# A change to a kernel

A Trainium2 kernel in Tile for eight cores. Each change is traced through the code before it is run; then its result is given, and at the end why.

## The inputs

From the reference program:

~~~python
D_MODEL = 1024
BATCH = 1
SEQ = 256
DEPTH = 1
HEAD_DIM = 128
H_DELTA = D_MODEL // HEAD_DIM
DK_DELTA = HEAD_DIM
DV_DELTA = HEAD_DIM
CONV_WIDTH = 4
CHUNK = 64
H_DIFF = D_MODEL // HEAD_DIM
DH_DIFF = HEAD_DIM // 2
DV_DIFF = HEAD_DIM
Q_BLOCK = 128
N_BUCKETS = 32
MAX_DISTANCE = 128
N_EXPERTS = 32
TOP_K = 4
D_FF = D_MODEL
SWIGLU_LIMIT = 7.0
SWIGLU_ALPHA = 1.702
EXPERT_BLOCK = 256
EPS = 1e-6
W_DELTA_QK = H_DELTA * DK_DELTA
W_DELTA_V = H_DELTA * DV_DELTA
W_DIFF_QK = H_DIFF * 2 * DH_DIFF
W_DIFF_V = H_DIFF * DV_DIFF
CONV_CH = 2 * W_DELTA_QK + W_DELTA_V
IN_SPLITS = (W_DELTA_QK, W_DELTA_QK, W_DELTA_V, W_DELTA_V, H_DELTA, H_DELTA,
             W_DIFF_QK, W_DIFF_QK, W_DIFF_V, D_MODEL, D_MODEL)
D_IN = sum(IN_SPLITS)
kernel_name = 'hybrid_gdn_diffattn_moe_block'
_drawn_inputs = setup_float32
def setup_float32(seed: int = 0) -> dict:
    key = jax.random.key(0)
    ks = jax.random.split(key, 24)
    def nrm(k, shape, scale):
        return scale * jax.random.normal(k, shape, jnp.float32)
    dt = jnp.exp(jax.random.uniform(ks[5], (DEPTH, H_DELTA), jnp.float32, math.log(1e-3), math.log(1e-1)))
    return {
        'x': nrm(ks[0], (BATCH, SEQ, D_MODEL), 1.0),
        'g_mix': 1.0 + nrm(ks[1], (DEPTH, D_MODEL), 0.02),
        'w_in': nrm(ks[2], (DEPTH, D_MODEL, D_IN), D_MODEL ** -0.5),
        'b_gate': nrm(ks[3], (DEPTH, 2, D_MODEL), 0.1),
        'conv_w': nrm(ks[4], (DEPTH, CONV_WIDTH, CONV_CH), CONV_WIDTH ** -0.5),
        'a_log': jnp.log(jax.random.uniform(ks[6], (DEPTH, H_DELTA), jnp.float32, 1.0, 16.0)),
        'dt_bias': dt + jnp.log(-jnp.expm1(-dt)),
        'g_delta_out': 1.0 + nrm(ks[7], (DEPTH, DV_DELTA), 0.02),
        'q_norm': 1.0 + nrm(ks[8], (DEPTH, DH_DIFF), 0.02),
        'k_norm': 1.0 + nrm(ks[9], (DEPTH, DH_DIFF), 0.02),
        'lambda_q1': nrm(ks[10], (DEPTH, DH_DIFF), 0.1),
        'lambda_k1': nrm(ks[11], (DEPTH, DH_DIFF), 0.1),
        'lambda_q2': nrm(ks[12], (DEPTH, DH_DIFF), 0.1),
        'lambda_k2': nrm(ks[13], (DEPTH, DH_DIFF), 0.1),
        'g_subln': 1.0 + nrm(ks[14], (DEPTH, DV_DIFF), 0.02),
        'rel_bias': nrm(ks[15], (N_BUCKETS, H_DIFF), 0.5),
        'w_o': nrm(ks[16], (DEPTH, D_MODEL, D_MODEL), D_MODEL ** -0.5),
        'g_ffn': 1.0 + nrm(ks[17], (DEPTH, D_MODEL), 0.02),
        'w_router': nrm(ks[18], (DEPTH, D_MODEL, N_EXPERTS), D_MODEL ** -0.5),
        'b_router': nrm(ks[19], (DEPTH, N_EXPERTS), 0.01),
        'w_up': nrm(ks[20], (DEPTH, N_EXPERTS, D_MODEL, 2 * D_FF), D_MODEL ** -0.5),
        'b_up': nrm(ks[21], (DEPTH, N_EXPERTS, 2 * D_FF), 0.02),
        'w_down': nrm(ks[22], (DEPTH, N_EXPERTS, D_FF, D_MODEL), D_FF ** -0.5),
        'b_down': nrm(ks[23], (DEPTH, N_EXPERTS, D_MODEL), 0.02),
    }
def setup_float32(seed=0):
    import zlib
    import numpy as np
    out = dict(_drawn_inputs(seed))
    spreads = {}
    factors = {'lambda_q1': 5.385, 'b_up': 5.65, 'b_down': 6.483, 'g_delta_out': 3.145}
    for name, (base, spread) in spreads.items():
        noise = np.random.default_rng([zlib.crc32(name.encode()), seed]).standard_normal(out[name].shape)
        drawn = base * np.exp(spread * noise) if base else spread * noise
        out[name] = __import__('jax').numpy.asarray(drawn.astype(out[name].dtype))
    for name, factor in factors.items():
        out[name] = (out[name] * factor).astype(out[name].dtype)
    return out
def setup_inputs():
    return {k: jnp.asarray(v).astype(jnp.bfloat16) for k, v in setup_float32(0).items()}
~~~

## The kernel

This version passes the check below. Parts that the changes do not touch are left out, as marked.

~~~python
from contextlib import ExitStack
import numpy as np
import ml_dtypes
import concourse.bass as bass
from concourse import mybir
BF = mybir.dt.bfloat16
HF = mybir.dt.float16
F32 = mybir.dt.float32
A = mybir.AluOpType
ACT = mybir.ActivationFunctionType
AX = mybir.AxisListType
ET = mybir.EngineType
EPS = 1e-6
ALL = [list(range(8))]
SEQ = ["m", "d", "m", "m", "f", "d", "m", "b", "f", "m", "d", "f", "b", "m", "d", "r", "m",
       "qf", "mfv", "mqvf", "mv", "mqvf", "mfvl", "mqvfg", "mqvlf", "mqgfg", "mqlgf", "mqgfg", "mqgf", "mfgg", "mfgg", "mfgg",
       "mf", "mf", "f", "m"]
CAP = 64
GATE = 27
NWARM = 12
def input_shard_spec():
    a = ("core_a", "core_b", "hbm")
    return {
        "w_up": (None, a, None, None),
        "w_down": (None, a, None, None),
        "b_up": (None, a, None),
        "b_down": (None, a, None),
        "w_o": (None, a, None),
        "a_log": (None, a),
        "dt_bias": (None, a),
        "rel_bias": (None, a),
    }
def _pack(cols):
    off, o = {}, 0
    for k, v in cols.items():
        off[k] = (o, o + v.shape[1])
        o += v.shape[1]
    return np.concatenate([np.asarray(v, np.float32) for v in cols.values()], 1).astype(np.float16), off
def _consts():
# ... lines 40 to 58 left out
    for m in range(256):
        oh[bucket[255 - m], m] = 1
    s4 = np.zeros((4, 4, CAP), np.float32)
    for k in range(4):
        s4[k, k, :] = 1
    bf = ml_dtypes.bfloat16
    return _pack(keep), _pack(mixc), oh.astype(bf), s4.reshape(4, 4 * CAP).astype(bf), np.eye(128).astype(np.float16)
def kernel(tc, ins, outs):
    nc = tc.nc
    V, S, T, G, SP = nc.vector, nc.scalar, nc.tensor, nc.gpsimd, nc.sync
    out = outs[0]
    (ck, koff), (cm, moff), coh, cs4, cid = _consts()
    h_k = nc.inline_tensor(ck, name="cst_k")
    h_m = nc.inline_tensor(cm, name="cst_m")
    h_oh = nc.inline_tensor(coh, name="cst_oh")
    h_s4 = nc.inline_tensor(cs4, name="cst_s4")
    h_id = nc.inline_tensor(cid, name="cst_id")
    pid = nc.partition_id()
    def dep(a, b):
        tc.add_manual_dep(
            a.ins, b.ins.name,
            mybir.DependencyInfo(mybir.DependencyClass.Sync, mybir.DependencyReason.DATA), reason="order")
    with ExitStack() as st:
# ... lines 82 to 85 left out
        def sb(shape, dt, name, tag=None, bufs=None):
            return cur[0].tile(shape, dt, name=name, tag=tag or name, bufs=bufs)
        def x4(shape, dt, name):
            return cp.tile(shape, dt, name=name, tag="x4", bufs=2)
        def big(shape, dt, name):
            return wp.tile(shape, dt, name=name, tag="w")
        def bank(shape, dt, name, tag="b", bufs=8):
            return ps.tile(shape, dt, name=name, tag=tag, bufs=bufs)
        CK = sb([128, ck.shape[1]], HF, "CK")
        ident = sb([128, 128], HF, "ident")
        identb = sb([128, 128], BF, "identb")
        xo = sb([32, 1024], BF, "xo")
        bup = sb([128, 2048], BF, "bup")
        bdn = sb([4, 1024], BF, "bdn")
        s4 = sb([128, 4, CAP], BF, "s4")
        rowT = sb([128, 40], F32, "rowT")
        hgf = sb([128, 8, 128], F32, "hgf")
        hgb = hgf[:].rearrange("p a f -> p (a f)").bitcast(BF).rearrange("p (q t f) -> p q t f", q=4, t=2)
# ... lines 104 to 115 left out
        def ckc(n):
            a, b = koff[n]
            return CK[:, a:b]
        CM = sb([128, cm.shape[1]], HF, "CM")
        def cc(n):
            a, b = moff[n]
            return CM[:, a:b]
        triw = cc("tri")
        x_sb = x4([128, 2, 1024], BF, "x_sb")
        rows = sb([8, 128], BF, "rows")
# ... lines 126 to 130 left out
        wba = sb([128, 8, 16], BF, "wba")
        cw = ins["conv_w"][0]
        chain = []
        def load_wi(i):
            d = SP.dma_start(out=wi[i], in_=w3[:, :, bass.ds(pid * 128 + offs[i], 128)])
            if len(chain) >= 3:
                dep(d, chain[-3])
            chain.append(d)
        rowsC = sb([12, 128], BF, "rowsC")
        adt = sb([128, 2], BF, "adt")
        lmb = sb([128, 4, 64], BF, "lmb")
        rb = sb([32, 1], BF, "rb")
        oh = sb([32, 384], BF, "oh")
        wo = sb([128, 1024], BF, "wo")
        for t in range(2):
            SP.dma_start(out=x_sb[:, t, :], in_=ins["x"][0, t * 128:(t + 1) * 128, :])
        S.dma_start(out=ident[:], in_=h_id[:])
        S.dma_start(out=rows[0:8, :], in_=ins["g_mix"].rearrange("o (k c) -> (o k) c", k=8))
        load_wi(0)
        for g in (1, 0, 2):
            S.dma_start(out=rowsC[4 * g:4 + 4 * g, :], in_=cw[:, bass.ds(pid * 128 + g * 1024, 128)])
        S.preload_act_table_set("natural_log_exp_and_others")
        SP.dma_start(out=wba[:], in_=w3[:, :, 4096:4112])
        G.dma_start(out=adt[:, 0:1], in_=ins["a_log"][:, :].partition_broadcast(128)[:, 0, :])
        G.dma_start(out=adt[:, 1:2], in_=ins["dt_bias"][:, :].partition_broadcast(128)[:, 0, :])
        G.dma_start(out=CM[:], in_=h_m[:])
        G.dma_start(out=rb[:], in_=ins["rel_bias"][:, :])
        load_wi(3)
        G.dma_start(out=oh[:], in_=h_oh[:])
        for i, n in enumerate(["q_norm", "k_norm"]):
            for m in range(2):
                G.dma_start(out=rowsB[8 + i:9 + i, m * 64:(m + 1) * 64], in_=ins[n][:, :])
        G.memset(bup[:], 0.0)
        G.memset(s4[:], 0.0)
        load_wi(4)
        SP.dma_start(out=rowsB[10:12, :], in_=ins["b_gate"][0, :, bass.ds(pid * 128, 128)])
        SP.dma_start(out=rowsB[12:13, :], in_=ins["g_delta_out"][:, :])
        load_wi(1)
        SP.dma_start(out=rowsB[13:14, :], in_=ins["g_subln"][:, :])
        SP.dma_start(out=rowsB[0:8, :], in_=ins["g_ffn"].rearrange("o (k c) -> (o k) c", k=8))
        load_wi(2)
        load_wi(5)
        for i, n in enumerate(["lambda_q1", "lambda_q2", "lambda_k1", "lambda_k2"]):
            (G if i % 2 else SP).dma_start(out=lmb[:, i, :], in_=ins[n][:, :].partition_broadcast(128)[:, 0, :])
        load_wi(6)
        SP.dma_start(out=wr[:], in_=ins["w_router"][0].rearrange("(k p) e -> p k e", p=128))
        load_wi(7)
        for t in range(2):
            SP.dma_start(out=xo[t * 16:(t + 1) * 16, :], in_=ins["x"][0, bass.ds(pid * 16 + t * 128, 16), :])
        load_wi(8)
        SP.dma_start(out=CK[:], in_=h_k[:])
        d = SP.dma_start(out=wo[:], in_=ins["w_o"][0])
        dep(d, chain[-3])
        chain.append(d)
        SP.dma_start(out=br[:], in_=ins["b_router"][:, :].partition_broadcast(32)[:, 0, :])
        SP.dma_start(out=bup[0:4, :], in_=ins["b_up"][0])
        SP.dma_start(out=bdn[:], in_=ins["b_down"][0])
        SP.dma_start(out=s4[0:4].rearrange("k a c -> k (a c)"), in_=h_s4[:])
        sh = {}
        wu = [[[None] * 2 for _ in range(4)] for _ in range(4)]
        wd = [[None] * 4 for _ in range(4)]
        def wpiece(shape, name, i):
            if i < 28 or i >= 36:
                return wp.tile(shape, BF, name=name, tag="w")
            return sh["wp2"].tile(shape, BF, name=name, tag="w2")
        def bulk(e, cuts=()):
            n = 12 * e
            src = ins["w_up"][0, e].rearrange("(h k p) c -> h p k c", p=128, k=4)
            for pr in range(2):
                for kh in range(2):
                    for b in range(2):
# ... lines 202 to 205 left out
                        n += 1
                        d = SP.dma_start(out=w[:], in_=src[kh][:, :, c * 512:(c + 1) * 512])
                        dep(d, chain[-3])
                        chain.append(d)
                        wu[e][c][kh] = w
            for c in range(4):
                w = wpiece([128, 2, 1024], f"wd{e}_{c}", n)
                n += 1
                d = SP.dma_start(out=w[:], in_=ins["w_down"][0, e, c * 256:(c + 1) * 256, :].rearrange("(k p) c -> p k c", p=128))
                dep(d, chain[-3])
                chain.append(d)
                wd[e][c] = w
        def bulk_all(e):
            for _ in bulk(e):
                pass
# ... lines 221 to 223 left out
        xpad = sb([128, 3, 260], HF, "xpad")
        dg = sb([128, 12, 128], HF, "dg")
        qkg = sb([128, 2], F32, "qkg")
        gs8 = sb([128, 1], F32, "gs8")
        hT = x4([128, 8, 256], HF, "hT")
        ss = sb([128, 2], F32, "ss")
        rs = sb([128, 2], F32, "rs")
        rsd = sb([128, 2, 128], F32, "rsd")
        rsb = sb([128, 256], F32, "rsb")
# ... lines 233 to 236 left out
        def f1(name, bufs=5):
            return sb([128, 256], F32, name, tag="f1", bufs=bufs)
        def sig_steps(o, z):
            S.activation(o, z, ACT.Exp, scale=-1.0)
            yield
            S.activation(o, o, ACT.Ln, bias=1.0)
            S.activation(o, o, ACT.Exp, scale=-1.0)
            yield
        def sig(o, z):
            for _ in sig_steps(o, z):
                pass
        def rsq(dst, src, scale):
            S.activation(dst, src, ACT.Ln, bias=epsT[:, 0:1], scale=scale)
            S.activation(dst, dst, ACT.Exp, scale=-0.5)
        def proj(dst, i):
            for k in range(8):
                T.matmul(dst, lhsT=wi[i][:, k, :], rhs=hT[:, k, :], start=(k == 0), stop=(k == 7))
        def conv(g):
            pc = bank([128, 256], F32, f"pc{g}")
            for j in range(4):
                T.matmul(pc[:], lhsT=dg[:, g * 4 + j, :], rhs=xpad[:, g, j:j + 256], start=(j == 0), stop=(j == 3))
            return pc
        def ev(c, dst, src):
            if c == 0:
                V.tensor_copy(dst, src)
            else:
                S.copy(dst, src)
        def main():
            V.memset(epsT[:], EPS)
            V.memset(onesf[:], 1.0)
            V.memset(xpad[:, :, 0:3], 0.0)
            V.memset(ones[:], 1.0)
            V.tensor_copy(identb[:], ident[:])
            V.tensor_copy(idf[:], ident[:])
            pr = bank([128, 8], BF, "pr")
            T.transpose(out=pr[:], in_=rows[:], identity=identb[0:8, 0:8])
            V.tensor_copy(rowT[:, 0:8], pr[:])
            pT = [bank([128, 2, 256], BF, f"pT{kk}") for kk in range(4)]
            for t in range(2):
                for k in range(8):
                    T.transpose(out=pT[k // 2][:, k % 2, t * 128:(t + 1) * 128], in_=x_sb[:, t, k * 128:(k + 1) * 128], identity=identb[:])
                if t == 0:
                    prC = bank([128, 12], BF, "prC")
                    T.transpose(out=prC[:], in_=rowsC[:], identity=identb[0:12, 0:12])
                    V.tensor_copy(rowT[:, 8:20], prC[:])
                    for j in (4, 5, 6, 7):
                        V.tensor_scalar(dg[:, j, :], ident[:], rowT[:, 8 + j:9 + j], None, A.mult)
                    for j in (0, 1, 2, 3, 8, 9, 10, 11):
                        G.tensor_scalar(dg[:, j, :], ident[:], rowT[:, 8 + j:9 + j], None, A.mult)
            for t in range(2):
                S.activation(jk[:], x_sb[:, t, :], ACT.Square, accum_out=ss[:, t:t + 1])
            for k in range(6):
                V.tensor_scalar(hT[:, k, :], pT[k // 2][:, k % 2, :], rowT[:, k:k + 1], None, A.mult)
            rsq(rs[:], ss[:], 1.0 / 1024)
            for t in range(2):
                V.tensor_scalar(rsd[:, t, :], idf[:], rs[:, t:t + 1], None, A.mult)
            V.tensor_scalar(hT[:, 6, :], pT[3][:, 0, :], rowT[:, 6:7], None, A.mult)
            S.activation(hT[:, 7, :], pT[3][:, 1, :], ACT.Copy, scale=rowT[:, 7:8])
            pj = bank([128, 256], F32, "pjk")
            prs = bank([128, 256], F32, "prs")
            for k in range(8):
                T.matmul(pj[:], lhsT=wi[0][:, k, :], rhs=hT[:, k, :], start=(k == 0), stop=(k == 7))
                if k == 5:
                    T.matmul(prs[:], lhsT=onesf[:], rhs=rsd[:].rearrange("p a b -> p (a b)"), start=True, stop=True)
            S.copy(rsb[:], prs[:])
            V.tensor_tensor(xpad[:, 1, 3:259], pj[:], rsb[:], A.mult)
            yield
            pc = conv(1)
            yield
            zk = f1("zk")
            V.tensor_scalar(zk[:], pc[:], -40.0, None, A.max)
            th = f1("thk")
            sig(th[:], zk[:])
            yield
            sk = f1("sk")
# ... lines 312 to 317 left out
            rn = f1("rnk")
            rsq(rn[:], pn[:], 1.0)
            yield
            kn = sb([128, 256], HF, "kn")
# ... lines 322 to 327 left out
            E = sh["E"]
            AT = sb([128, 3, 128], HF, "AT")
# ... lines 330 to 332 left out
            for n in range(3):
                V.tensor_tensor(ATm[:, n], AT[:, 0:3:2, :], cc(f"m{n}").unsqueeze(1).to_broadcast([128, 2, 128]), A.mult)
            for n in range(3, 7):
                G.tensor_tensor(ATm[:, n], AT[:, 0:3:2, :], cc(f"m{n}").unsqueeze(1).to_broadcast([128, 2, 128]), A.mult)
            TTc, Tc = [None, None], [None, None]
            for c in range(2):
                pP = bank([128, 128], F32, f"pP0{c}")
                T.matmul(pP[:], lhsT=ident[:], rhs=ident[:], start=True, stop=False)
                T.matmul(pP[:], lhsT=ATm[:, 0, c, :], rhs=ident[:], start=False, stop=True)
                TTc[c] = sb([128, 128], HF, f"TT0{c}", tag=f"TT{c}", bufs=2)
                V.tensor_tensor(TTc[c][:], ident[:], ATm[:, 0, c, :], A.add)
                Tc[c] = sb([128, 128], HF, f"T0{c}", tag=f"T{c}", bufs=2)
                ev(c, Tc[c][:], pP[:])
            yield
            for n in range(1, 7):
                IP = [None, None]
                for c in range(2):
                    pP = bank([128, 128], F32, f"pP{n}{c}")
                    T.matmul(pP[:], lhsT=ident[:], rhs=ident[:], start=True, stop=False)
                    T.matmul(pP[:], lhsT=ATm[:, n, c, :], rhs=Tc[c][:], start=False, stop=True)
                    IP[c] = sb([128, 128], HF, f"IP{n}{c}", tag=f"IP{c}", bufs=2)
                    ev(c, IP[c][:], pP[:])
                yield
                for c in range(2):
                    p2 = bank([128, 2, 128], F32, f"pT{n}{c}")
                    if n < 6:
                        T.matmul(p2[:, 0, :], lhsT=TTc[c][:], rhs=IP[c][:], start=True, stop=True)
# ... lines 360 to 368 left out
            BT = sb([128, 128], HF, "BT")
# ... lines 370 to 390 left out
            rno = f1("rno")
            rsq(rno[:], pno[:], 1.0 / 128)
            yield
            V.tensor_tensor(og1[:], og1[:], rno[:], A.mult)
            mixT = sb([128, 256], HF, "mixT")
            V.tensor_tensor(mixT[:], og1[:], sh["od"][:], A.add)
            part = x4([128, 2, 1024], HF, "part")
            for t in range(2):
# ... lines 399 to 403 left out
        def decay():
            pba = bank([128, 2, 16], F32, "pba")
            for t in range(2):
                for k in range(8):
                    T.matmul(pba[:, t, :], lhsT=hT[:, k, t * 128:(t + 1) * 128], rhs=wba[:, k, :], start=(k == 0), stop=(k == 7))
            adf = sb([128, 2], F32, "adf")
            V.tensor_copy(adf[:], adt[:])
            ba = sb([128, 2, 2], F32, "ba")
            for t in range(2):
                V.tensor_scalar(ba[:, t, :].unsqueeze(2), pba[:, t].rearrange("p (b h) -> p b h", b=2)[:, :, bass.ds(pid, 1)], rs[:, t:t + 1], None, A.mult)
            beta = sb([128, 2], F32, "beta")
            av = sb([128, 2], F32, "av")
            ab = sb([128, 2], F32, "ab")
            gg = sb([128, 2], F32, "gg")
            ea = sb([128, 1], F32, "ea")
            V.tensor_scalar(av[:], ba[:, :, 1], adf[:, 1:2], None, A.add)
            V.tensor_scalar(beta[:], ba[:, :, 0], -40.0, None, A.max)
            S.activation(ea[:], adf[:, 0:1], ACT.Exp)
            S.activation(ab[:], av[:], ACT.Abs)
            S.activation(ab[:], ab[:], ACT.Exp, scale=-1.0)
            S.activation(ab[:], ab[:], ACT.Ln, bias=1.0)
            yield
            V.scalar_tensor_tensor(gg[:], av[:], 0.0, ab[:], A.max, A.add)
            V.tensor_scalar(gg[:], gg[:], ea[:, 0:1], -1.0, A.mult, A.mult)
            gh = sb([128, 2, 2], HF, "gh")
            V.tensor_copy(gh[:, 0, :], gg[:])
            V.tensor_tensor(gh[:, 1, :], gg[:], gh[:, 0, :], A.subtract)
            gb2 = sb([128, 2, 2, 128], HF, "gb2")
            V.tensor_copy(gb2[:], gh[:].unsqueeze(3).to_broadcast([128, 2, 2, 128]))
            pg = bank([128, 260], F32, "pg")
            for i in range(2):
                T.matmul(pg[:, 0:256], lhsT=gb2[:, i, 0, :], rhs=triw[:], start=(i == 0), stop=False)
                T.matmul(pg[:, 128:256], lhsT=gb2[:, i, 1, :], rhs=triw[:, 0:128], start=False, stop=False)
            for i in range(2):
                T.matmul(pg[:, 256:257], lhsT=triw[:, 0:128], rhs=gh[:, i, 0:1], start=False, stop=False)
                T.matmul(pg[:, 257:258], lhsT=ones[:], rhs=gh[:, i, 0:1], start=False, stop=False)
                T.matmul(pg[:, 257:258], lhsT=triw[:, 0:128], rhs=gh[:, i, 1:2], start=False, stop=(i == 1))
            yield
            gcc = sb([128, 2], F32, "gcc")
            V.tensor_copy(gcc[:], pg[:, 256:258])
            E = sb([128, 3, 128], F32, "E")
            sh["E"] = E
            V.tensor_scalar(E[:, 0:2, :].rearrange("p a b -> p (a b)"), pg[:, 0:256], gcc[:, 0:1], 0.0, A.subtract, A.min)
            V.tensor_scalar(E[:, 2, :], pg[:, 128:256], gcc[:, 1:2], 0.0, A.subtract, A.min)
            S.activation(E[:], E[:], ACT.Exp)
            sig(beta[:], beta[:])
            yield
            V.scalar_tensor_tensor(E[:, 0, :], E[:, 0, :], beta[:, 0:1], triw[:, 0:128], A.mult, A.mult)
            V.tensor_scalar(E[:, 1, :], E[:, 1, :], beta[:, 0:1], None, A.mult)
            V.scalar_tensor_tensor(E[:, 2, :], E[:, 2, :], beta[:, 1:2], triw[:, 0:128], A.mult, A.mult)
            yield
        def qch():
            pjq = bank([128, 256], F32, "pjq")
            proj(pjq[:], 1)
            yield
            V.tensor_tensor(xpad[:, 0, 3:259], pjq[:], rsb[:], A.mult)
            pc = conv(0)
            yield
            z = f1("zq")
            V.tensor_scalar(z[:], pc[:], -40.0, None, A.max)
            th = f1("thq")
            yield from sig_steps(th[:], z[:])
            V.tensor_tensor(th[:], th[:], z[:], A.mult)
            sq = sb([128, 256], BF, "sqq")
            S.activation(sq[:], th[:], ACT.Square)
            yield
            pn = bank([128, 256], F32, "pnq")
            T.matmul(pn[:], lhsT=ones[:], rhs=sq[:], start=True, stop=True)
            rn = f1("rnq")
            rsq(rn[:], pn[:], 1.0)
            yield
            qn = sb([128, 256], HF, "qn")
            V.tensor_tensor(qn[:], th[:], rn[:], A.mult)
            yield
            pkq = bank([128, 3, 128], F32, "pkq")
            kn = sh["kn"]
            T.matmul(pkq[:, 0:2, :], lhsT=kn[:, 0:128], rhs=qn[:], start=True, stop=True)
            T.matmul(pkq[:, 2, :], lhsT=kn[:, 128:256], rhs=qn[:, 128:256], start=True, stop=True)
            yield
            QKT = sb([128, 3, 128], HF, "QKT")
            V.scalar_tensor_tensor(QKT[:], pkq[:], 128 ** -0.5, sh["E"][:], A.mult, A.mult)
            sh["QKT"] = QKT
        def vch():
            pj = bank([128, 256], F32, "pjv")
            proj(pj[:], 2)
            yield
            V.tensor_tensor(xpad[:, 2, 3:259], pj[:], rsb[:], A.mult)
            pc = conv(2)
            yield
            z = f1("zv")
            V.tensor_scalar(z[:], pc[:], -40.0, None, A.max)
            th = f1("thv")
            yield from sig_steps(th[:], z[:])
            sv = sb([128, 256], HF, "sv")
            V.tensor_tensor(sv[:], th[:], z[:], A.mult)
            yield
            v2 = sb([128, 2, 128], HF, "v2")
            nA = sb([128, 128], HF, "nA")
            pv = bank([128, 3, 128], HF, "pv")
            for t in range(2):
                T.transpose(out=pv[:, t, :], in_=sv[:, t * 128:(t + 1) * 128], identity=ident[:])
            T.transpose(out=pv[:, 2, :], in_=sh["AT"][:, 1, :], identity=ident[:])
            yield
            V.tensor_copy(v2[:], pv[:, 0:2, :])
            S.activation(nA[:], pv[:, 2, :], ACT.Copy, scale=-1.0)
            sh["v2"], sh["nA"] = v2, nA
        def rowprep():
            prB = bank([128, 14], BF, "prB")
            T.transpose(out=prB[:], in_=rowsB[:], identity=identb[0:14, 0:14])
            V.tensor_copy(rowT[:, 20:34], prB[:])
            V.tensor_scalar(qkg[:, 0:1], rowT[:, 28:29], 0.125, None, A.mult)
            V.tensor_copy(qkg[:, 1:2], rowT[:, 29:30])
            V.tensor_scalar(gs8[:], rowT[:, 33:34], 0.8, None, A.mult)
            yield
        def bias():
# ... lines 519 to 524 left out
            fd = nc.dram_tensor("fd_scratch", [1, 384], HF)
            fw = G.dma_start(out=fd[:, :], in_=fb[:])
            Hk = sb([128, 256], HF, "Hk")
            fr = G.dma_start(out=Hk[:], in_=bass.AP(fd, 0, [[1, 128], [1, 256]]))
            dep(fr, fw)
            sh["Hk"] = Hk
        def lamb():
            lp = sb([128, 2, 64], F32, "lp")
            ld = sb([128, 2], F32, "ld")
            nlam = sb([128, 1], F32, "nlam")
            sh["nlam"] = nlam
            V.tensor_tensor(lp[:], lmb[:, 0:2, :], lmb[:, 2:4, :], A.mult)
            V.tensor_reduce(ld[:], lp[:], AX.X, A.add)
            yield
            S.activation(ld[:], ld[:], ACT.Exp)
            yield
            V.tensor_scalar(nlam[:], ld[:, 0:1], ld[:, 1:2], 0.2, A.subtract, A.add)
        def diff():
            qkd = sb([128, 2, 256], HF, "qkd")
            qks = sb([128, 2, 256], F32, "qks", tag="f2", bufs=3)
            sqd = sb([128, 2, 256], BF, "sqd")
            rnd = sb([128, 2, 256], F32, "rnd", tag="f2", bufs=3)
            for i, slot in ((1, 3), (0, 4)):
                pd = bank([128, 256], F32, f"pd{i}")
                proj(pd[:], slot)
                yield
                V.tensor_tensor(qks[:, i, :], pd[:], rsb[:], A.mult)
                S.activation(sqd[:, i, :], qks[:, i, :], ACT.Square)
                yield
                pnd = bank([128, 256], F32, f"pnd{i}")
                T.matmul(pnd[:], lhsT=cc("bd"), rhs=sqd[:, i, :], start=True, stop=True)
                rsq(rnd[:, i, :], pnd[:], 1.0 / 64)
                yield
                V.scalar_tensor_tensor(qkd[:, i, :], qks[:, i, :], qkg[:, i:i + 1], rnd[:, i, :], A.mult, A.mult)
            Hk = sh["Hk"]
            mx = sb([128, 2, 2], F32, "mx")
            zs = sb([128, 2, 2], F32, "zs")
            P1 = sb([128, 2, 384], F32, "P1")
            vd = sb([128, 2, 128], HF, "vd")
            for m in range(2):
# ... lines 565 to 568 left out
                T.matmul(pS[:, 0:128], lhsT=qkd[ms, 0, 0:128], rhs=qkd[ms, 1, 0:128], start=False, stop=False)
                T.matmul(pS[:, 128:384], lhsT=qkd[ms, 0, 128:256], rhs=qkd[ms, 1, :], start=False, stop=True)
                yield
                for t, sl in enumerate([slice(0, 128), slice(128, 384)]):
                    V.tensor_reduce(mx[:, m, t:t + 1], pS[:, sl], AX.X, A.max, negate=True)
                yield
                for t, sl in enumerate([slice(0, 128), slice(128, 384)]):
                    S.activation(P1[:, m, sl], pS[:, sl], ACT.Exp, bias=mx[:, m, t:t + 1], accum_out=zs[:, m, t:t + 1])
            pvd = bank([128, 2, 128], F32, "pvd")
            for t in range(2):
                for k in range(8):
                    T.matmul(pvd[:, t, :], lhsT=hT[:, k, t * 128:(t + 1) * 128], rhs=wi[5][:, k, :], start=(k == 0), stop=(k == 7))
            yield
            for t in range(2):
                V.tensor_scalar(vd[:, t, :], pvd[:, t, :], rs[:, t:t + 1], None, A.mult)
            V.reciprocal(zs[:], zs[:])
            V.tensor_scalar(zs[:, 1, :], zs[:, 1, :], sh["nlam"][:, 0:1], -1.0, A.mult, A.mult)
            yield
            at = sb([128, 384], HF, "at")
            for t, sl in enumerate([slice(0, 128), slice(128, 384)]):
                G.tensor_scalar(P1[:, 1, sl], P1[:, 1, sl], zs[:, 1, t:t + 1], None, A.mult)
            yield
            for t, sl in enumerate([slice(0, 128), slice(128, 384)]):
                V.scalar_tensor_tensor(at[:, sl], P1[:, 0, sl], zs[:, 0, t:t + 1], P1[:, 1, sl], A.mult, A.add)
            yield
            pat = bank([128, 3, 128], HF, "pat")
            for i in range(3):
                T.transpose(out=pat[:, i, :], in_=at[:, i * 128:(i + 1) * 128], identity=ident[:])
            yield
            atT = sb([128, 3, 128], HF, "atT")
# ... lines 599 to 608 left out
            pnod = bank([128, 256], F32, "pnod")
            T.matmul(pnod[:], lhsT=ones[:], rhs=sod[:], start=True, stop=True)
            rod = f1("rod")
            rsq(rod[:], pnod[:], 1.0 / 128)
            yield
            V.tensor_tensor(od[:], od[:], rod[:], A.mult)
            sh["od"] = od
        def gates():
            sg = sb([128, 3, 256], F32, "sg")
            za = sb([128, 256], F32, "za")
            for q in (2, 0, 1):
                pz = bank([128, 256], F32, f"pz{q}")
                proj(pz[:], 6 + q)
                yield
                if q == 0:
                    V.tensor_tensor(za[:], pz[:], rsb[:], A.mult)
                    G.tensor_scalar(sg[:, 0, :], za[:], -40.0, None, A.max)
                else:
                    V.tensor_tensor(sg[:, q, :], pz[:], rsb[:], A.mult)
                    G.tensor_scalar(sg[:, q, :], sg[:, q, :], rowT[:, 29 + q:30 + q], -40.0, A.add, A.max)
                yield
                yield from sig_steps(sg[:, q, :], sg[:, q, :])
                if q == 2:
                    V.tensor_scalar(G2[:], sg[:, 2, :], gs8[:, 0:1], None, A.mult)
                elif q == 0:
                    V.scalar_tensor_tensor(za[:], za[:], rowT[:, 32:33], sg[:, 0, :], A.mult, A.mult)
                else:
                    V.tensor_tensor(G1[:], za[:], sg[:, 1, :], A.mult)
        with tc.manual_schedule(engines={ET.PE, ET.DVE, ET.Activation}):
            m = main()
            ch = {"d": decay(), "q": qch(), "v": vch(), "r": rowprep(), "b": bias(), "f": diff(), "g": gates(), "l": lamb()}
            def run(seq):
                for c in seq:
                    if c == "m":
                        next(m, None)
                    else:
                        next(ch[c], "end")
            for seq in SEQ:
                run(seq)
            for g in [*ch.values(), m]:
# ... lines 649 to 655 left out
        next(b2)
        G.tensor_tensor(wrg[:], wr[:], rowT[:, 20:28].unsqueeze(2).to_broadcast([128, 8, 32]), A.mult)
        recv = x4([128, 2, 1024], HF, "recv")
        with tc.collective(replica_groups=ALL, shared_outs=[recv[:]], sems=1) as c:
# ... lines 660 to 662 left out
        with tc.manual_schedule(engines={ET.PE, ET.DVE, ET.Activation}):
            pxt = bank([128, 8, 2, 16], F32, "pxt")
            pxr = bank([128, 256], F32, "pxr")
            for k in range(8):
                T.matmul(pxt[:, k], lhsT=xo[:, k * 128:(k + 1) * 128], rhs=ident[0:32, 0:32], start=(k == 0), stop=False)
            for q in range(4):
                T.matmul(pxr[q * 32:q * 32 + 32, :], lhsT=ident[0:32, 0:32], rhs=xo[:, q * 256:(q + 1) * 256], start=True, stop=False)
            for k in range(8):
                for t in range(2):
# ... lines 672 to 682 left out
            def logits(ks):
                for k in ks:
                    T.matmul(plg[:, 0:32], lhsT=x2T[:, k, :], rhs=wrg[:, k, :], start=(k == 0), stop=(k == 7))
# ... lines 686 to 689 left out
            for i in range(NWARM):
                pw = bank([128, 512], F32, f"warm{i}") if i == 0 else pw
                T.matmul(pw[:], lhsT=identb[:], rhs=bup[:, 0:512], start=True, stop=True)
            rr = sb([128, 1], F32, "rr")
            S.activation(rr[:], pss[:, 0:1], ACT.Ln, bias=epsT[:, 0:1], scale=1.0 / 1024)
            S.activation(rr[:], rr[:], ACT.Exp, scale=-0.5)
            S.activation(hrow[:, 0:256], pxr[:], ACT.Copy, scale=rr[:, 0:1])
            lg = sb([32, 32], F32, "lg")
            V.scalar_tensor_tensor(lg[:], plg[:, 0:32], rr[0:32, 0:1], br[:], A.mult, A.add)
            mx8 = sb([32, 8], F32, "mx8")
            V.max(mx8[:], lg[:])
            nm = sb([32, 1], F32, "nm")
            V.tensor_scalar(nm[:], mx8[:, 0:1], -1.0, None, A.mult)
# ... lines 703 to 705 left out
            ex = sb([32, 32], F32, "ex")
            S.activation(ex[:], lg[:], ACT.Exp, bias=nm[:, 0:1])
            tdum = sb([1, 1], F32, "tdum")
            S.activation(tdum[:], nm[0:1, 0:1], ACT.Tanh)
# ... lines 710 to 735 left out
        def combine_weights():
            for t in range(2):
                for e in range(4):
                    V.tensor_scalar(Pw[:, t, e], ckc("iota").unsqueeze(1).to_broadcast([128, 2, CAP]), posm[:, t, e:e + 1],
                                    wl[:, t, e:e + 1], A.is_equal, A.mult)
            pPw = bank([128, 4, 256], BF, "pPw")
# ... lines 742 to 753 left out
        def bias_down(wlT):
            for t in range(2):
                for b in range(2):
                    acc[t][b] = bank([128, 512], F32, f"acc{t}{b}")
                    T.matmul(acc[t][b][:], lhsT=wlT[:, t * 128:(t + 1) * 128], rhs=bdn[:, b * 512:(b + 1) * 512], start=True, stop=False)
        def overflow(e, j, wuo, wdo, bks):
            n = f"{e}{j}"
            po = sb([128, 2], F32, "po" + n, tag="o_po")
            V.tensor_scalar(po[:], posm[:, :, e], -float(CAP * j), None, A.add)
            pm = sb([128, 2, 2, CAP], BF, "pm" + n, tag="o_pm")
            for t in range(2):
# ... lines 765 to 770 left out
            xs = sb([128, 8, CAP], BF, "oxs" + n, tag="o_xs")
            V.tensor_tensor(xs[:], px, rowT[:, 20:28].unsqueeze(2).to_broadcast([128, 8, CAP]), A.mult)
            pw = bks[2][0:CAP, 0:256].rearrange("p (t c) -> p t c", t=2)
            for t in range(2):
# ... lines 775 to 778 left out
            for c in range(4):
                pu = bks[1][0:CAP, :]
                T.matmul(pu, lhsT=s4[:, e, :], rhs=bup[:, c * 512:(c + 1) * 512], start=True, stop=False)
                for k in range(8):
                    T.matmul(pu, lhsT=xs[:, k, :], rhs=wuo[c * 2 + k // 4][:, k % 4, :], start=False, stop=(k == 7))
# ... lines 784 to 786 left out
                ac = sb([CAP, 256], BF, f"oac{n}{c}", tag="ac", bufs=2)
                V.tensor_scalar(gm[:], pu[:, 0::2], 7.0, None, A.min)
                S.activation(tg[:], gm[:], ACT.Tanh, scale=0.851)
                V.tensor_scalar(lc[:], pu[:, 1::2], -7.0, 7.0, A.max, A.min)
                V.scalar_tensor_tensor(lc[:], lc[:], 1.0, gm[:], A.add, A.mult)
                V.scalar_tensor_tensor(ac[:], tg[:], 1.0, lc[:], A.add, A.mult)
                pa = bks[2][:, 0:2 * CAP].rearrange("p (i c) -> p i c", i=2)
                for i in range(2):
# ... lines 795 to 797 left out
            for b in range(2):
                sl = slice(b * 512, (b + 1) * 512)
                py = bks[b][0:CAP, :]
                for k in range(8):
                    T.matmul(py, lhsT=acT[:, k, :], rhs=wdo[k // 2][:, k % 2, sl], start=(k == 0), stop=(k == 7))
                S.activation(ye[:, sl], py, ACT.Copy, scale=0.5)
                for t in range(2):
                    T.matmul(bks[2][:], lhsT=pwT[:, t, :], rhs=ye[:, sl], start=True, stop=True)
                    of = sb([128, 512], F32, f"of{n}{b}{t}", tag="o_f")
                    S.copy(of[:], bks[2][:])
                    V.tensor_tensor(acc[t][b][:], acc[t][b][:], of[:], A.add)
        def all_overflow():
            engs = (ET.PE, ET.DVE, ET.Activation, ET.SP)
            cntv = nc.values_load(cnt[0:1, 4:5], engines=engs, min_val=0, max_val=256)
            with tc.If(cntv > CAP, preferred_fallthrough_block=False):
                bks = [bank([128, 512], F32, f"obk{i}") for i in range(3)]
                wuo = [wp.tile([128, 4, 512], BF, name=f"wuo{i}", tag="w") for i in range(8)]
                wdo = [wp.tile([128, 2, 1024], BF, name=f"wdo{i}", tag="w") for i in range(4)]
# ... lines 816 to 843 left out
        def up_el(e, pr):
            pu = pus[e, pr]
            gm = sb([128, 256], F32, f"gm{e}{pr}", tag="gm", bufs=2)
            lc = sb([128, 256], F32, f"lc{e}{pr}", tag="lc", bufs=2)
            tg = sb([128, 256], F32, f"tg{e}{pr}", tag="tg", bufs=2)
            ac = sb([128, 256], BF, f"ac{e}{pr}", tag="ac", bufs=2)
            V.tensor_scalar(gm[:], pu[:, 0::2], 7.0, None, A.min)
            S.activation(tg[:], gm[:], ACT.Tanh, scale=0.851)
            V.tensor_scalar(lc[:], pu[:, 1::2], -7.0, 7.0, A.max, A.min)
            V.scalar_tensor_tensor(lc[:], lc[:], 1.0, gm[:], A.add, A.mult)
            V.scalar_tensor_tensor(ac[:], tg[:], 1.0, lc[:], A.add, A.mult)
            acs[e, pr] = ac
        def tr(e, pr):
            pat = bank([128, 2, 128], F32, f"paT{e}{pr}")
            for j in range(2):
                for h in range(2):
                    c = j * 128 + h * 64
                    T.matmul(pat[h * 64:h * 64 + 64, j, :], lhsT=acs[e, pr][:, c:c + 64], rhs=identb[:], start=True, stop=True)
            S.copy(actT[e][:, pr * 2:pr * 2 + 2, :], pat[:])
# ... lines 863 to 876 left out
        def comb(e):
            for t in range(2):
                for b in range(2):
                    T.matmul(acc[t][b][:], lhsT=PwT[b * 64:b * 64 + 64, e, t * 128:(t + 1) * 128], rhs=yes[e][b * 64:b * 64 + 64, :],
                             start=False, stop=(e == 3))
# ... lines 882 to 962 left out
~~~

## The check

Each version is built for the chip and then run in the instruction-level simulator with its race detector on. The run must end, and the outputs must be finite and agree with the reference within bounds. A version can fail by a data race, a semaphore race, a deadlock, NaN or inf, wrong values, a read of memory that it has not written, or a refusal by the build. The simulator fills memory that was never written with NaN and refuses most reads of bytes that still belong to an earlier tile. Tile gives a tile its slot at its first write; tiles of one tag take their slots in the order in which the code first writes them, while other ready work may be reordered; a deadlock over slots is found when the kernel is built.

## Change 1, to the kernel above

~~~diff
--- before.py
+++ after.py
@@ -12,9 +12,9 @@
 ET = mybir.EngineType
 EPS = 1e-6
 ALL = [list(range(8))]
-SEQ = ["m", "d", "m", "m", "f", "d", "m", "b", "f", "m", "d", "f", "b", "m", "d", "r", "m",
-       "qf", "mfv", "mqvf", "mv", "mqvf", "mfvl", "mqvfg", "mqvlf", "mqgfg", "mqlgf", "mqgfg", "mqgf", "mfgg", "mfgg", "mfgg",
-       "mf", "mf", "f", "m"]
+SEQ = ["m", "d", "m", "m", "f", "f", "d", "m", "f", "d", "m", "f", "d", "m", "r", "f", "m", "f", "b", "f", "b", "f",
+ "mqfl", "mqfl", "mqvfl", "mvqf", "mvqfg", "mvqfg", "mvqfg", "mvqfg", "mvqfg", "mvqfgg", "mfgg", "mfgg", "mfgg", "mfgg", "gg",
+ "mf", "mf", "f", "m"]
 CAP = 64
 GATE = 27
 NWARM = 12
@@ -146,22 +146,22 @@
             SP.dma_start(out=x_sb[:, t, :], in_=ins["x"][0, t * 128:(t + 1) * 128, :])
         S.dma_start(out=ident[:], in_=h_id[:])
         S.dma_start(out=rows[0:8, :], in_=ins["g_mix"].rearrange("o (k c) -> (o k) c", k=8))
+        S.preload_act_table_set("natural_log_exp_and_others")
         load_wi(0)
         for g in (1, 0, 2):
-            S.dma_start(out=rowsC[4 * g:4 + 4 * g, :], in_=cw[:, bass.ds(pid * 128 + g * 1024, 128)])
-        S.preload_act_table_set("natural_log_exp_and_others")
+            G.dma_start(out=rowsC[4 * g:4 + 4 * g, :], in_=cw[:, bass.ds(pid * 128 + g * 1024, 128)])
         SP.dma_start(out=wba[:], in_=w3[:, :, 4096:4112])
         G.dma_start(out=adt[:, 0:1], in_=ins["a_log"][:, :].partition_broadcast(128)[:, 0, :])
         G.dma_start(out=adt[:, 1:2], in_=ins["dt_bias"][:, :].partition_broadcast(128)[:, 0, :])
-        G.dma_start(out=CM[:], in_=h_m[:])
+        SP.dma_start(out=CM[:], in_=h_m[:])
         G.dma_start(out=rb[:], in_=ins["rel_bias"][:, :])
         load_wi(3)
         G.dma_start(out=oh[:], in_=h_oh[:])
         for i, n in enumerate(["q_norm", "k_norm"]):
             for m in range(2):
                 G.dma_start(out=rowsB[8 + i:9 + i, m * 64:(m + 1) * 64], in_=ins[n][:, :])
-        G.memset(bup[:], 0.0)
-        G.memset(s4[:], 0.0)
+        V.memset(bup[:], 0.0)
+        V.memset(s4[:], 0.0)
         load_wi(4)
         SP.dma_start(out=rowsB[10:12, :], in_=ins["b_gate"][0, :, bass.ds(pid * 128, 128)])
         SP.dma_start(out=rowsB[12:13, :], in_=ins["g_delta_out"][:, :])
@@ -251,6 +251,8 @@
         def proj(dst, i):
             for k in range(8):
                 T.matmul(dst, lhsT=wi[i][:, k, :], rhs=hT[:, k, :], start=(k == 0), stop=(k == 7))
+                if k == 3:
+                    yield
         def conv(g):
             pc = bank([128, 256], F32, f"pc{g}")
             for j in range(4):
@@ -279,19 +281,21 @@
                     prC = bank([128, 12], BF, "prC")
                     T.transpose(out=prC[:], in_=rowsC[:], identity=identb[0:12, 0:12])
                     V.tensor_copy(rowT[:, 8:20], prC[:])
-                    for j in (4, 5, 6, 7):
-                        V.tensor_scalar(dg[:, j, :], ident[:], rowT[:, 8 + j:9 + j], None, A.mult)
                     for j in (0, 1, 2, 3, 8, 9, 10, 11):
                         G.tensor_scalar(dg[:, j, :], ident[:], rowT[:, 8 + j:9 + j], None, A.mult)
             for t in range(2):
                 S.activation(jk[:], x_sb[:, t, :], ACT.Square, accum_out=ss[:, t:t + 1])
-            for k in range(6):
+            rsq(rs[:], ss[:], 1.0 / 1024)
+            for k in range(2):
                 V.tensor_scalar(hT[:, k, :], pT[k // 2][:, k % 2, :], rowT[:, k:k + 1], None, A.mult)
-            rsq(rs[:], ss[:], 1.0 / 1024)
             for t in range(2):
                 V.tensor_scalar(rsd[:, t, :], idf[:], rs[:, t:t + 1], None, A.mult)
-            V.tensor_scalar(hT[:, 6, :], pT[3][:, 0, :], rowT[:, 6:7], None, A.mult)
-            S.activation(hT[:, 7, :], pT[3][:, 1, :], ACT.Copy, scale=rowT[:, 7:8])
+            for k in (2, 3, 4):
+                V.tensor_scalar(hT[:, k, :], pT[k // 2][:, k % 2, :], rowT[:, k:k + 1], None, A.mult)
+            for k in (5, 6, 7):
+                S.activation(hT[:, k, :], pT[k // 2][:, k % 2, :], ACT.Copy, scale=rowT[:, k:k + 1])
+            for j in (4, 5, 6, 7):
+                V.tensor_scalar(dg[:, j, :], ident[:], rowT[:, 8 + j:9 + j], None, A.mult)
             pj = bank([128, 256], F32, "pjk")
             prs = bank([128, 256], F32, "prs")
             for k in range(8):
@@ -413,27 +417,26 @@
                 V.tensor_scalar(ba[:, t, :].unsqueeze(2), pba[:, t].rearrange("p (b h) -> p b h", b=2)[:, :, bass.ds(pid, 1)], rs[:, t:t + 1], None, A.mult)
             beta = sb([128, 2], F32, "beta")
             av = sb([128, 2], F32, "av")
-            ab = sb([128, 2], F32, "ab")
+            nu = sb([128, 4], F32, "nu")
             gg = sb([128, 2], F32, "gg")
             ea = sb([128, 1], F32, "ea")
+            S.activation(ea[:], adf[:, 0:1], ACT.Exp)
             V.tensor_scalar(av[:], ba[:, :, 1], adf[:, 1:2], None, A.add)
-            V.tensor_scalar(beta[:], ba[:, :, 0], -40.0, None, A.max)
-            S.activation(ea[:], adf[:, 0:1], ACT.Exp)
-            S.activation(ab[:], av[:], ACT.Abs)
-            S.activation(ab[:], ab[:], ACT.Exp, scale=-1.0)
-            S.activation(ab[:], ab[:], ACT.Ln, bias=1.0)
-            yield
-            V.scalar_tensor_tensor(gg[:], av[:], 0.0, ab[:], A.max, A.add)
+            V.tensor_scalar(nu[:, 2:4], ba[:, :, 0], -1.0, 40.0, A.mult, A.min)
+            V.scalar_tensor_tensor(nu[:, 0:2], av[:], -1.0, av[:], A.mult, A.min)
+            S.activation(nu[:], nu[:], ACT.Exp)
+            S.activation(nu[:], nu[:], ACT.Ln, bias=1.0)
+            S.activation(beta[:], nu[:, 2:4], ACT.Exp, scale=-1.0)
+            yield
+            V.scalar_tensor_tensor(gg[:], av[:], 0.0, nu[:, 0:2], A.max, A.add)
             V.tensor_scalar(gg[:], gg[:], ea[:, 0:1], -1.0, A.mult, A.mult)
             gh = sb([128, 2, 2], HF, "gh")
             V.tensor_copy(gh[:, 0, :], gg[:])
             V.tensor_tensor(gh[:, 1, :], gg[:], gh[:, 0, :], A.subtract)
-            gb2 = sb([128, 2, 2, 128], HF, "gb2")
-            V.tensor_copy(gb2[:], gh[:].unsqueeze(3).to_broadcast([128, 2, 2, 128]))
             pg = bank([128, 260], F32, "pg")
             for i in range(2):
-                T.matmul(pg[:, 0:256], lhsT=gb2[:, i, 0, :], rhs=triw[:], start=(i == 0), stop=False)
-                T.matmul(pg[:, 128:256], lhsT=gb2[:, i, 1, :], rhs=triw[:, 0:128], start=False, stop=False)
+                T.matmul(pg[:, 0:256], lhsT=gh[:, i, 0:1].to_broadcast([128, 128]), rhs=triw[:], start=(i == 0), stop=False)
+                T.matmul(pg[:, 128:256], lhsT=gh[:, i, 1:2].to_broadcast([128, 128]), rhs=triw[:, 0:128], start=False, stop=False)
             for i in range(2):
                 T.matmul(pg[:, 256:257], lhsT=triw[:, 0:128], rhs=gh[:, i, 0:1], start=False, stop=False)
                 T.matmul(pg[:, 257:258], lhsT=ones[:], rhs=gh[:, i, 0:1], start=False, stop=False)
@@ -446,7 +449,6 @@
             V.tensor_scalar(E[:, 0:2, :].rearrange("p a b -> p (a b)"), pg[:, 0:256], gcc[:, 0:1], 0.0, A.subtract, A.min)
             V.tensor_scalar(E[:, 2, :], pg[:, 128:256], gcc[:, 1:2], 0.0, A.subtract, A.min)
             S.activation(E[:], E[:], ACT.Exp)
-            sig(beta[:], beta[:])
             yield
             V.scalar_tensor_tensor(E[:, 0, :], E[:, 0, :], beta[:, 0:1], triw[:, 0:128], A.mult, A.mult)
             V.tensor_scalar(E[:, 1, :], E[:, 1, :], beta[:, 0:1], None, A.mult)
@@ -454,7 +456,7 @@
             yield
         def qch():
             pjq = bank([128, 256], F32, "pjq")
-            proj(pjq[:], 1)
+            yield from proj(pjq[:], 1)
             yield
             V.tensor_tensor(xpad[:, 0, 3:259], pjq[:], rsb[:], A.mult)
             pc = conv(0)
@@ -485,7 +487,7 @@
             sh["QKT"] = QKT
         def vch():
             pj = bank([128, 256], F32, "pjv")
-            proj(pj[:], 2)
+            yield from proj(pj[:], 2)
             yield
             V.tensor_tensor(xpad[:, 2, 3:259], pj[:], rsb[:], A.mult)
             pc = conv(2)
@@ -546,7 +548,7 @@
             rnd = sb([128, 2, 256], F32, "rnd", tag="f2", bufs=3)
             for i, slot in ((1, 3), (0, 4)):
                 pd = bank([128, 256], F32, f"pd{i}")
-                proj(pd[:], slot)
+                yield from proj(pd[:], slot)
                 yield
                 V.tensor_tensor(qks[:, i, :], pd[:], rsb[:], A.mult)
                 S.activation(sqd[:, i, :], qks[:, i, :], ACT.Square)
@@ -578,7 +580,7 @@
             for t in range(2):
                 for k in range(8):
                     T.matmul(pvd[:, t, :], lhsT=hT[:, k, t * 128:(t + 1) * 128], rhs=wi[5][:, k, :], start=(k == 0), stop=(k == 7))
-            yield
+                yield
             for t in range(2):
                 V.tensor_scalar(vd[:, t, :], pvd[:, t, :], rs[:, t:t + 1], None, A.mult)
             V.reciprocal(zs[:], zs[:])
@@ -618,14 +620,14 @@
             za = sb([128, 256], F32, "za")
             for q in (2, 0, 1):
                 pz = bank([128, 256], F32, f"pz{q}")
-                proj(pz[:], 6 + q)
+                yield from proj(pz[:], 6 + q)
                 yield
                 if q == 0:
                     V.tensor_tensor(za[:], pz[:], rsb[:], A.mult)
-                    G.tensor_scalar(sg[:, 0, :], za[:], -40.0, None, A.max)
+                    V.tensor_scalar(sg[:, 0, :], za[:], -40.0, None, A.max)
                 else:
                     V.tensor_tensor(sg[:, q, :], pz[:], rsb[:], A.mult)
-                    G.tensor_scalar(sg[:, q, :], sg[:, q, :], rowT[:, 29 + q:30 + q], -40.0, A.add, A.max)
+                    V.tensor_scalar(sg[:, q, :], sg[:, q, :], rowT[:, 29 + q:30 + q], -40.0, A.add, A.max)
                 yield
                 yield from sig_steps(sg[:, q, :], sg[:, q, :])
                 if q == 2:
~~~

### Trace

1. The diff, hunk by hunk.
 - `SEQ`: a new interleaving of chains m, d, q, v, r, b, f, g, l.
 - Loads: `rowsC` moves to G, `CM` to SP, the table preload moves earlier, and the `bup`/`s4` memsets move to V.
 - `proj`: becomes a generator with a yield after k=3.
 - Main: `dg[:,4..7]` is written later, `rsq(rs)` earlier, and `hT` 5..7 on ACT.
 - Decay: `nu` [128,4] replaces `ab`, the sigmoid for `beta` folds into step 1, and `gb2` gives way to a broadcast `gh` as lhsT.
 - `qch`, `vch`, `diff` and `gates` use `yield from proj`; `pvd` yields per t; the clamps in gates move from G to V.

2. Loads. All eight `rowsC` readers come through one transpose after three G DMAs that fill rows 4-7, 0-3 and 8-11, so all 12 rows are written. `pid` already serves SP, S and V slices. `V.memset(bup[:])` and `V.memset(s4[:])` precede the SP DMAs into rows 0:4 in program order, and Tile records the overlap. NWARM matmuls read `bup` after both. The preload names the same set.

3. Is `proj` ever called without iteration, making it a no-op? Printed calls: `qch`, `vch`, `diff`, `gates`, each with `yield from`. Main and `decay` use explicit loops. Each call resumes at k=4 with start false, and the bank is its own tile, so no foreign `first_mm` can clear its bits while it is open.

4. Main's first step. `rsq(rs)` needs `ss` and `epsT`, both written above. `rsd` needs `idf` and `rs`. DVE writes hT 0..4 and ACT hT 5..7, all before the k loop. Does `pT[2]` collide, with k=4 read by V and k=5 by S? The Trainium skill's PSUM page says two engines reading one bank and quadrant collide. The tracker serializes any same-bank pair of two engines within a tensor, so the ACT read waits for the DVE read. `pT[3]` is read by ACT only. `dg[:,4..7]` is written before the yield, and `conv(1)` runs in m2.

5. Decay arithmetic. `nu[:,2:4]` = min(-z, 40), the same bound as max(z,-40) negated. `nu[:,0:2]` = min(-av, av) = -|av|. Exp, then Ln with bias 1, gives log(1+e^-|av|) and log(1+e^-z); `beta` = exp of the negative of the latter. All four columns are written before the Exp. e^40 is about 2.4e17, finite in fp32. `gg` is unchanged in value.

6. Broadcast lhsT. `gh[:, i, 0:1]` has 128 partitions and a zero column step over 128; partitions still come from dim 0. `gb2[:, i, 0, :]` held that very value 128 times. The weight-load page's column step range of -1023 to 1024 contains 0. Dtypes remain fp16 on both sides.

7. Chain order, d against m. New: m1 d1 m2 m3 f1 f2 d2 m4 f3 d3 m5 f4 d4 m6 r f5 m7. Before, d4 followed m6; now it precedes it, so E is complete no later than before. `rsb` is written in m1, before f3.

8. Chain f. Steps now: f1/f2 proj, f3 qks, f4 norm, f5 `qkg` and next proj, f6, f7, f8, f9 reads `sh["Hk"]`. `r` precedes f5, so `qkg` is written. Both b steps precede f8. The old list also gave exactly two b before its f7 read Hk, so two nexts finish `bias`. f15 reads `nlam`; f9..f12 fall at m8..m11, f15 at m14, and l1..l3 at m8, m9, m10. Closed.

9. Chain q. It now takes ten nexts: q1 at m8, q3 conv at m10, q6 square at m13, q9 `pkq` at m16, q10 `QKT` at m17. Formerly QKT came at m18 after m. It is earlier, hence available.

10. Chain v. Eight nexts: v1 m10, v3 conv m12, v4 m13, v6 sv m15, v7 pv m16, v8 m17, which sets `sh["v2"]` and `sh["nA"]`. Formerly m14. Does main read them in m15..m17? The reading lines lie in main's left-out part. Printed facts: E was complete only after old m6, so AT is m7 or later; TT0 ends a step, and six loop trips follow with at least one yield each. With a second yield per trip, n=6 starts at m18 or later, and a consumer after BT is later still. With one yield only, a read at m15 would be possible. No printed line shows such a read.

11. Chain g. Sixteen nexts are needed (3 times 5, plus 1). The list gives 5+2+8+2 = 17 before m22. G2 is written at g6, in `mvqfgg` (m17). `diff` uses its output stage after `atT`, f19 or later, at m18 or later. G1 is written at g16, before m22; formerly it finished after m21. Closed.

12. `od`. Formerly at most 20 f nexts came before the final m; three yields are added, needing at most 23, and the list gives 8+14+3 = 25. Closed.

13. Tag `f1`, 5 slots. First writes: zk, thk, sk, rnk, zq and thq (m11), zv and thv (m13), rnq (m14), then the od group from about m18. The sixth tile needs zk dead, and it is after main's early steps. The tenth needs zq, last read in q6 at m13; the eleventh and the twelfth need free slots, and thq is read by `qn` at q8, m15, zv at m15. No cycle.

14. Banks, 8 slots of one bank each. With up to two new banks per m step: pjq (m8, read m10) sees pS0, 2, 2 = 5 later ones. pS0 (m8, read m10) sees 2+2+pc0+pjv = 6. pjv (m10, read m12) sees pS1+2+2 = 5. pvd (m12, read m14) sees pz2+2+2+pnq = 6. pv (m16, read m17) sees pkq+2 = 3. All stay below 8, so no bank's reader stands behind the writer that reuses it.

15. Gates clamps on V. `sg` (for q = 0, `za`) is written by V, then clamped by V, in place except for q = 0; Tile places the wait that a same-engine read after write needs. The -40 bound is kept.

16. pvd: group t=0 closes before its yield; t=1 starts with `start` and clears bits only. Data of t=0 stays, as the PSUM page states, and nothing accumulates onto it again.

17. Weighing. Nothing printed fails. The riskiest new access is main's read of v2/nA, now set at m17; it is covered by the six loop trips that precede it, if each trip has its second yield. Next is the shared `pT[2]` bank, closed by serialization. The forecast is a pass.

Verdict before the run: it passes the check (chance of passing: 80 in 100).

### Result

The version passed the check.

## Why change 1 passed

A near version read memory that it had not written, or went out of bounds:

~~~text
concourse.bass_interp.WorkerFailure: Worker process crashed during simulation: 1 (exit code 1), 2 (exit code 1), 3 (exit code 1), 4 (exit code 1), 5 (exit code 1), 6 (exit code 1), 7 (exit code 1), 8 (exit code 1)
Worker 1 raised RuntimeError: Attempt to read data for sbuf tensor qkg_244 (id: 67) accessed memory that's uninitialized
(The other workers' errors are in this exception's `raised`, and on stderr.)
~~~

From that version to this one:

~~~diff
--- before.py
+++ after.py
@@ -13,6 +13,6 @@
 EPS = 1e-6
 ALL = [list(range(8))]
-SEQ = ["m", "d", "m", "m", "f", "f", "d", "m", "f", "d", "m", "f", "d", "m", "f", "m", "f", "b", "f", "b", "f", "r",
- "mqf", "mqf", "mqvfl", "mvqf", "mvqflg", "mvqfg", "mvqflg", "mvqfg", "mvqfg", "mvqfgg", "mfgg", "mfgg", "mfgg", "mfgg", "gg",
+SEQ = ["m", "d", "m", "m", "f", "f", "d", "m", "f", "d", "m", "f", "d", "m", "r", "f", "m", "f", "b", "f", "b", "f",
+ "mqfl", "mqfl", "mqvfl", "mvqf", "mvqfg", "mvqfg", "mvqfg", "mvqfg", "mvqfg", "mvqfgg", "mfgg", "mfgg", "mfgg", "mfgg", "gg",
  "mf", "mf", "f", "m"]
 CAP = 64
~~~

The likeliest place to break is the new count of steps in `diff`. `proj` now yields after `k == 3`, so the first norm takes four nexts: two for the projection, one for `qks`, one for `rsq`. The fifth next emits `V.scalar_tensor_tensor(qkd[:, i, :], ..., qkg[:, i:i + 1], ...)` with `i` = 1. `rowprep` writes both `qkg` columns in its single step. The entry `"m", "r", "f", "m"` puts that step directly before f5, so the write is emitted first and Tile can order the read behind it.

The near version had `"m", "f", "m", "f", "b", "f", "b", "f", "r"`: f5 came before `r`. The read was emitted with no earlier write to depend on. All eight workers crashed, and the one whose error is printed, worker 1, stopped on `qkg_244` as uninitialized. The deciding rule comes from the code (emission order of the generators) and the message.

The same edit moved `l`. f15 falls at m14 and reads `sh["nlam"]`. In the near list the third `l`, which writes `nlam`, stood at m14 after that `f`. Now the three stand at m8, m9 and m10. The message does not reach this second late write, so its effect is not run.

The old kernel was protected by its list: `qkg` was first read at f4, after `r`.

On a chip. No chip run of this version is shown, and a pass in the simulator leaves that open.

The trace in hindsight. The forecast was right. Step 8 decided it: it recounts f1 to f5, places `r` before f5, and f15 at m14 behind l3 at m10. Those counts hold.

One step is false. Step 2: "All eight `rowsC` readers"; there are twelve `dg` builds, four on V and eight on G, all from the one transpose.

Step 10 rested on left-out lines of `main`; the pass settles that `v2` and `nA` are set at m17 before their use. Steps 13 and 14 assumed the tiles and banks of unseen lines; the finished build settles that no slot cycle exists. Step 11 likewise leaned on unseen uses of `G2`.

To carry over. When yields are added inside generators driven by a hand-written list, recount which next emits each read of a tile written by another chain, here `qkg` at f5 and `nlam` at f15, and check that the writer's entry stands earlier in the list.
